# A change to a kernel

A Trainium2 kernel in Tile. Each change is traced through the code before it is run; then its result is given, and at the end why.

## The inputs

From the reference program:

~~~python
D_MODEL = 1024
BATCH = 1
SEQ = 512
DEPTH = 1
MEM_LEN = 256
MLA_HEADS = 8
QK_NOPE = 64
QK_ROPE = 32
V_HEAD = 64
Q_LORA = 256
KV_LORA = 256
ROPE_THETA = 10000.0
Q_BLOCK = 128
S5_GROUP_CH = 16
S5_WIDTH = 512
S5_GROUPS = S5_WIDTH // S5_GROUP_CH
S5_STATE = 64
DT_MIN = 1e-3
DT_MAX = 1e-1
XATTN_HEADS = 4
XATTN_HEAD_DIM = 128
N_EXPERTS = 64
TOP_K = 8
N_EXPERT_GROUPS = 8
TOPK_GROUPS = 4
EXPERT_FF = 256
SHARED_FF = 256
ROUTED_SCALE = 2.5
MOE_BLOCK = 128
LN_EPS = 1e-5
RMS_EPS = 1e-6
DEEPNORM_ALPHA = (2.0 * DEPTH) ** 0.25
DEEPNORM_BETA = (8.0 * DEPTH) ** -0.25
IN_SIZES = (Q_LORA, KV_LORA, QK_ROPE, S5_WIDTH, D_MODEL, D_MODEL)
IN_WIDTH = sum(IN_SIZES)
IN_OFFSETS = tuple(int(v) for v in np.cumsum(IN_SIZES)[:-1])
_first_inputs = first_inputs
_narrow_inputs = first_inputs
D_MIX = D_MODEL
D_A = D_MIX // 2
D_B = D_MIX - D_A
HEAD_DIM = 64
H_A = D_A // HEAD_DIM
H_B = D_B // HEAD_DIM
N_KV = 2
GQA = H_B // N_KV
D_KV = N_KV * HEAD_DIM
CHUNK = 128
N_GATES = 3
def setup_inputs(seed=0):
    out = dict(first_inputs(seed))
    for name, value in second_inputs(seed + 1).items():
        if name != "x":
            out[name + "_2"] = value
    return out
def setup_inputs(seed=0):
    import zlib
    import numpy as np
    out = dict(_drawn_inputs(seed))
    spreads = {}
    factors = {}
    for name, (base, spread) in spreads.items():
        noise = np.random.default_rng([zlib.crc32(name.encode()), seed]).standard_normal(out[name].shape)
        drawn = base * np.exp(spread * noise) if base else spread * noise
        out[name] = __import__('jax').numpy.asarray(drawn.astype(out[name].dtype))
    for name, factor in factors.items():
        out[name] = (out[name] * factor).astype(out[name].dtype)
    return out
~~~

## The kernel

This version passes the check below. Parts that the changes do not touch are left out, as marked.

~~~python
import math
from contextlib import ExitStack
import numpy as np
import concourse.bass as bass
import concourse.tile as tile
from concourse import mybir
from concourse._compat import with_exitstack
from concourse.masks import make_identity
F = mybir.dt.float32
R = mybir.dt.float32r
BF = mybir.dt.bfloat16
I32 = mybir.dt.int32
U32 = mybir.dt.uint32
AF = mybir.ActivationFunctionType
OP = mybir.AluOpType
# ... lines 16 to 19 left out
D = 1024
KD = D // P
# ... lines 22 to 25 left out
        self.tiles = [t.rearrange("p (c n) -> p c n", c=4) for t in tiles]
# ... lines 27 to 32 left out
class Rows:
    def __init__(self, net, pool):
        self.tiles = [pool.tile([P, D], F, tag=f"x{t}", name=net.name("x"), bufs=1) for t in range(NT)]
    def __getitem__(self, key):
        return self.tiles[key[1]][(key[0], key[2] if len(key) > 2 else slice(None))]
class Net:
# ... lines 39 to 74 left out
        self.ps = self.pst.enter_context(self.tc.tile_pool(name="ps", bufs=1, space=bass.MemoryType.PSUM,
                                                           reuse_waits="tile"))
# ... lines 77 to 79 left out
        return self.ps.tile([P, 512], F, tag=tag, name=self.name(tag), bufs=self.psb[tag])
# ... lines 81 to 84 left out
    def pool(self, name, bufs=1, side="left"):
# ... lines 86 to 88 left out
    def split(self, src, hi, lo, scale=None, eng=None):
        nc = self.nc
        if scale is None:
            first = nc.scalar.copy(hi, src)
            return first, (eng or nc.vector).tensor_tensor(lo, src, hi.bitcast(F), op=OP.subtract)
        else:
            nc.scalar.activation(hi, src, AF.Copy, scale=scale)
            nc.vector.scalar_tensor_tensor(lo, src, scale, hi.bitcast(F), op0=OP.mult, op1=OP.subtract)
    def set_wp(self, pool, ch, raw, hl, rawpool=None, rch=None):
        self.wp, self.CH, self.nraw, self.nhl, self.wslot = pool, ch, raw, hl, -1
        self.wrp, self.RCH = rawpool or pool, rch or ch
    def ring(self, name, raw, n):
        st = ExitStack()
        pools = [st.enter_context(self.tc.tile_pool(name=f"{name}{i}", bufs=1, side="right", reuse_waits="tile"))
                 for i in range(n + 1)]
        self.set_wp(pools[1:], 1024, raw, 2 * n, rawpool=pools[0])
        return st
    def wraw(self, parts, C, N):
        raw = self.wrp.tile([P, self.RCH], F, tag="raw", name=self.name("raw"), bufs=self.nraw)
        r = raw[:, :C * N].rearrange("p (c n) -> p c n", c=C)
        for src, cs, ns in (parts if isinstance(parts, list) else [(parts, slice(None), slice(None))]):
# ... lines 110 to 118 left out
    def wtiles(self, C, N, ring=None):
        if ring:
            hi, lo = ring(), ring()
        elif isinstance(self.wp, list):
            i = self.wslot = (self.wslot + 1) % (2 * len(self.wp))
            hi, lo = (self.wp[i // 2].tile([P, self.CH], R, tag=f"w{n}{i}", name=self.name("w" + n), bufs=1)
                      for n in ("hi", "lo"))
        else:
            hi = self.wp.tile([P, self.CH], R, tag="whi", name=self.name("whi"), bufs=self.nhl)
            lo = self.wp.tile([P, self.CH], R, tag="wlo", name=self.name("wlo"), bufs=self.nhl)
        f = lambda t: t[:, :C * N].rearrange("p (c n) -> p c n", c=C)
        return f(hi), f(lo)
    def wload(self, parts, C, N, ring=None, eng=None):
        raw = self.wraw(parts, C, N)
        hi, lo = self.wtiles(C, N, ring)
        m = lambda t: t.rearrange("p c n -> p (c n)")
        self.split(m(raw), m(hi), m(lo), eng=eng)
# ... lines 136 to 178 left out
        for nb in nb_list:
# ... lines 180 to 224 left out
    def layer_norm(self, z, g, b, out, pool, part=0, stats=None, banks=None):
        nc = self.nc
        r, ve, _ = stats or self.ln_stats([banks or z])[0]
        if banks:
            for i in range(2):
                nc.scalar.activation(z[:, i * 512:(i + 1) * 512], banks[i], AF.Identity, scale=r, bias=ve)
        else:
            nc.scalar.activation(z, z, AF.Identity, scale=r, bias=ve)
        for eng, cs in ((nc.vector, slice(0, D - part)), (nc.gpsimd, slice(D - part, D))):
# ... lines 234 to 236 left out
    def to_T(self, x, hi, lo, t, nchunk=KD):
        nc = self.nc
        ts = slice(t * P, (t + 1) * P)
        for c0 in range(0, nchunk, 4):
# ... lines 241 to 244 left out
            last = self.split(pt[:, :n, :], hi[:, c0:c0 + n, ts], lo[:, c0:c0 + n, ts])
        return last
# ... lines 247 to 276 left out
    def sincos_small(self, x, sh, pool):
# ... lines 278 to 315 left out
        e.tensor_tensor(cn, cn, t, op=OP.subtract)
# ... lines 317 to 342 left out
    def s5_params(self, p, tmp, loads):
# ... lines 344 to 370 left out
        def cmul(xr, xi, yr, yi, orr=None, oi=None, eng=e):
# ... lines 372 to 374 left out
            eng.tensor_tensor(orr, orr, t, op=OP.subtract)
# ... lines 376 to 394 left out
        e.tensor_tensor(ci, ci, t, op=OP.subtract)
# ... lines 396 to 405 left out
        cs = p.tile([P, 16, P], F, name="s5cos")
# ... lines 407 to 412 left out
        while m < P:
# ... lines 414 to 418 left out
            g.tensor_tensor(cs[:, :, hi], cs[:, :, hi], t1[:, :, lo], op=OP.subtract)
# ... lines 420 to 425 left out
        hs = [(slice(0, 64), slice(0, 16)), (slice(64, 128), slice(16, 32))]
# ... lines 427 to 430 left out
        for i, (x, y, op) in enumerate(((0, 1, OP.subtract), (1, 0, OP.add))):
# ... lines 432 to 439 left out
        def blocks(out, src, scale=1.0, eng=None):
            for ps_, hh in hs:
# ... lines 442 to 447 left out
        for k in range(1, 5):
            kr, ki = pw[k]
            for i in range(2):
# ... lines 451 to 453 left out
                e.tensor_tensor(w1, w1, w2_, op=OP.add if i else OP.subtract)
                blocks(G[i][:, :, k], w1, -1.0 if i else 1.0)
        for j in range(3):
            kr, ki = pw[3 - j]
            for i in range(2):
# ... lines 459 to 461 left out
                e.tensor_tensor(EBc[i][:, :, j], w1, w2_, op=OP.add if i else OP.subtract)
# ... lines 463 to 501 left out
    def s5_main(self, Uc, prm, p, yT):
        nc = self.nc
        e = nc.vector
        for q0 in range(0, 16, 4):
# ... lines 506 to 527 left out
            e.tensor_tensor(zi, zi, t2, op=OP.subtract)
# ... lines 529 to 536 left out
            e.tensor_tensor(xr[:, :, 1:], t1[:, :, :P - 1], t2[:, :, :P - 1], op=OP.subtract)
# ... lines 538 to 600 left out
    def attn_run(self, heads, pool, nkb=NT, causal=True, lag=None, ptb=2, fill=(), every=2, pooln=None):
# ... lines 602 to 610 left out
        at = every if callable(every) else lambda left: (nf - left) * every
# ... lines 612 to 624 left out
        def back(h, qb):
            mx, pf, n = st.pop((id(h), qb))
            if qb == 0:
                h["PT"] = [pool.tile([P, st_q * (NT - 1) + nkb, P], R, tag=f"PT{i}", name=self.name("PT"), bufs=ptb)
# ... lines 629 to 641 left out
        def out(h):
            po = h["po"]()
            PT = h["PT"]
            for kb in range(nkb):
                q0 = kb if causal else 0
                bl = slice(st_q * q0 + kb, st_q * (NT - 1) + kb + 1, st_q)
                self.mm3(po[:, q0 * P:], h["v"](kb), (PT[0][:, bl], PT[1][:, bl]),
                         h.get("first", True) and kb == 0, h.get("last", True) and kb == nkb - 1)
# ... lines 650 to 661 left out
    def lat_norm(self, xT, lat, gbc, pool):
        nc = self.nc
        def ev(t, nb, ps):
            jk = pool.tile([P, 512], F, tag="lj", name=self.name("lj"), bufs=2)
            ss = self.sm.tile([P, 2], F, tag="lss", name=self.name("lss"))
            for i in range(2):
                nc.scalar.activation(jk[:, i * 256:(i + 1) * 256], ps[:, i * 256:(i + 1) * 256], AF.Square,
# ... lines 669 to 671 left out
            for i in range(2):
                cs = slice(i * 256, (i + 1) * 256)
                nc.vector.scalar_tensor_tensor(jk[:, cs], ps[:, cs], r[:, i:i + 1], gbc[:, cs], op0=OP.mult,
                                               op1=OP.mult)
            self.to_T(jk, lat[0], lat[1], t, 4)
        self.proj_tok(xT, KD, self.a["w_in"][0], [0], ev)
    def mla(self, lat, kr, cosT, sinT, oT, pool, fill):
        nc, a = self.nc, self.a
        e = nc.vector
        V = [pool.tile([P, NT, 512], R, name=f"mV{i}") for i in range(2)]
        kt = [[pool.tile([96, S], R, name=f"mk{i}_{j}") for j in range(2)] for i in range(4)]
        wq = [pool.tile([P, 2, 512], R, name=f"wq{i}") for i in range(2)]
        wk = [pool.tile([P, 2, 512], R, name=f"wk{i}") for i in range(2)]
# ... lines 685 to 724 left out
        def pair(p2):
            pq = fchunk(wq, p2, 0)
            for h in (2 * p2, 2 * p2 + 1):
                q = qs[h] = [pool.tile([96, S], R, tag=f"mq{i}", name=self.name("mq"), bufs=3) for i in range(2)]
                hs = slice((h % 2) * 64, (h % 2) * 64 + 64)
                self.split(pq[hs], q[0][0:64], q[1][0:64], scale)
# ... lines 731 to 735 left out
                e.tensor_tensor(q[1][64:96], rs[64:96], q[0][64:96].bitcast(F), op=OP.subtract)
            pk = fchunk(wk, p2, 2)
            for h in (2 * p2, 2 * p2 + 1):
                hs = slice((h % 2) * 64, (h % 2) * 64 + 64)
                k = kt[h % 4]
                self.split(pk[hs], k[0][0:64], k[1][0:64])
# ... lines 742 to 753 left out
    def block1(self):
# ... lines 755 to 761 left out
        kr = [b1.tile([96, S], R, name=f"kr{i}") for i in range(2)]
# ... lines 763 to 765 left out
        lat = [lp.tile([P, 4, S], R, name=f"lat{i}") for i in range(2)]
# ... lines 767 to 769 left out
        xT = [px.tile([P, KD, S], R, name=f"xT{i}") for i in range(2)]
# ... lines 771 to 779 left out
        for t in range(NT):
            src = a["x"][0, t * P:(t + 1) * P, :]
            if t < 2:
                xt = Uc.rearrange("p q j f -> p (q j f)")[:, t * D:(t + 1) * D]
                nc.sync.dma_start(xt, src)
            else:
                xt = self.wraw(src.rearrange("p (c n) -> p c n", c=1), 1, D)[:, 0]
            last = self.to_T(xt, xT[0], xT[1], t)
# ... lines 788 to 796 left out
        with tc.issue_after(last[0].ins), tc.issue_after(last[1].ins):
# ... lines 798 to 805 left out
        ps = self.acc()
# ... lines 807 to 820 left out
        yT = [yp.tile([P, 4, S], R, name=f"yT{i}") for i in range(2)]
# ... lines 822 to 828 left out
        self.set_ps(at=3, tr=2, po=1, acc=2)
        mgs, mg = self.pool("mg")
        oT = [mg.tile([P, 4, S], R, name=f"oT{i}") for i in range(2)]
# ... lines 832 to 834 left out
        def glu(f):
            cs = slice(f * P, (f + 1) * P)
            c2 = slice(D + f * P, D + (f + 1) * P)
# ... lines 838 to 860 left out
        kT = [kv.tile([P, 4, 256], R, name=f"xk{i}") for i in range(2)]
        V = [kv.tile([P, 2, 512], R, name=f"xv{i}") for i in range(2)]
        w1s = self.ring("w1c", 4, 4)
        mrs, mr = self.pool("mrg")
        mrg = [mr.tile([P, KD, S], R, name=f"mrg{i}") for i in range(2)]
# ... lines 866 to 881 left out
        def rows(nm):
            t = ln.tile([P, D], F, tag=nm[-2:], name=self.name(nm), bufs=1)
            src = a[nm][0]
            nc.sync.dma_start(t, bass.AP(tensor=src.tensor, offset=src.offset, ap=[[0, P], [1, D]]))
# ... lines 886 to 908 left out
    def mem_kv(self, kT, V, mp, rows):
        nc, a = self.nc, self.a
        g, b = rows("mem_ln_g"), rows("mem_ln_b")
        mT = [mp.tile([P, KD, 256], R, name=f"mT{i}") for i in range(2)]
        for t in range(2):
            z = mp.tile([P, D], F, name=f"mz{t}")
# ... lines 915 to 924 left out
    def xattn(self, x1, kT, V, done, w1):
# ... lines 926 to 928 left out
        self.xt = lambda: xtp.tile([P, 2048], R, tag="xt", name=self.name("xt"), bufs=4)
        self.mcs, self.mc = self.pool("mc")
        self.gx = lambda i, dt=F, n=P: self.mc.tile([n, D], dt, tag=f"gx{i}", name=self.name("gx"), bufs=1)
        wr = self.wraw(a["w_router"][0].rearrange("(c p) n -> p c n", p=P), KD, 64)
        wrs = self.gx(2, R).rearrange("p (i c n) -> p i c n", i=2, c=KD)
        wrs = [wrs[:, i] for i in range(2)]
        self.split(wr, wrs[0], wrs[1])
        g, b = self.gx(0), self.gx(1)
        for tl, nm in ((g, "ln2_g"), (b, "ln2_b")):
            src = a[nm][0]
            nc.scalar.dma_start(tl, bass.AP(tensor=src.tensor, offset=src.offset, ap=[[0, P], [1, D]]))
        self.hls, hlp = self.pool("whl0")
        qs_, qp = self.pool("xq")
        qT = [qp.tile([P, 4, S], R, name=f"xqT{i}") for i in range(2)]
        self.table = self.dram.tile([S, self.TR, D], F, name="table")
# ... lines 944 to 955 left out
        self.set_ps(at=3, tr=2, po=1, acc=2)
# ... lines 957 to 991 left out
    def route(self, lg, pool, tmp):
        nc, a = self.nc, self.a
        e = nc.vector
        E = 64
        TE = [P, NT, E]
        bias = self.row(tmp, a["router_bias"][0], E, "rbias")
        sc = tmp.tile(TE, F, name="sc")
        nc.scalar.activation(sc, lg[:, :NT * E].rearrange("p (t e) -> p t e", t=NT), AF.Sigmoid)
# ... lines 1000 to 1069 left out
        off = tmp.tile([P, E], F, name="roff")
# ... lines 1071 to 1079 left out
        vals = pool.tile([P, NT, E, 7], BF, name="vals")
# ... lines 1081 to 1083 left out
        nc.gpsimd.tensor_copy(vals[:, :, :, 0], pi[:, :, None].to_broadcast([P, NT, E]))
# ... lines 1085 to 1088 left out
        e.tensor_tensor(W, W, vals[:, :, :, 3], op=OP.subtract)
        e.tensor_copy(vals[:, :, :, 4], W)
        e.tensor_tensor(W, W, vals[:, :, :, 4], op=OP.subtract)
        e.tensor_copy(vals[:, :, :, 5], W)
        cnt = pool.tile([P, E + 1], F, name="rcnt")
        e.tensor_copy(cnt[:, :E], off)
        e.tensor_reduce(cnt[:, E:], off, axis=AX.X, op=OP.max)
        cnti = pool.tile([P, E + 1], I32, name="rcnti")
# ... lines 1097 to 1100 left out
    def slot_steps(self, rk, vals, iota, n, pool, eng):
        nc = self.nc
        C = self.CAP
        idx, row = (pool.tile([C, n], I32, tag=x, name=self.name(x), bufs=3) for x in ("idx", "rowi"))
        w = pool.tile([C, n], F, tag="wsl", name=self.name("wsl"), bufs=3)
        ps = self.bank("lg")
# ... lines 1107 to 1128 left out
    def gather(self, gx, idx, pool, x2d, bufs=2):
        nc = self.nc
        C = self.CAP
        nc.gpsimd.indirect_dma_start(out=gx, out_offset=None, in_=x2d,
                                     in_offset=bass.IndirectOffsetOnAxis(ap=idx, axis=0),
                                     bounds_check=S - 1, oob_is_err=False)
        gT = [pool.tile([P, KD, C], R, tag=f"gT{i}", name=self.name("gT"), bufs=bufs) for i in range(2)]
        def turn(*halves):
            for c0 in halves or (0, 4):
                pt = self.trp()[:, :4 * C].rearrange("p (c n) -> p c n", c=4)
                for c in range(4):
                    nc.tensor.transpose(pt[:, c], gx[:, (c0 + c) * P:(c0 + c + 1) * P], self.ident[:C, :C])
# ... lines 1141 to 1143 left out
    def gated(self, gT, wgu, pool, between={}):
        nc = self.nc
        C = gT[0].shape[2]
        ps = self.acc()
# ... lines 1148 to 1156 left out
    def down(self, sg, wdn, pool, evac, by=2):
        self.down_of(self.turn_rows(sg, pool, by), wdn, evac)
    def turn_rows(self, sg, pool, by=2):
        nc = self.nc
        C = sg.shape[0]
# ... lines 1162 to 1165 left out
        aT = [pool.tile([P, 2, C], R, tag=f"aT{i}{C}", name=self.name("aT"), bufs=2) for i in range(2)]
        self.split(pt, aT[0], aT[1])
        return aT
    def down_of(self, aT, wdn, evac):
        C = aT[0].shape[2]
        hi, lo = wdn
        for nb in range(2):
# ... lines 1173 to 1184 left out
    def moe_overflow(self, rk, vals, cnt, iota, gx, table, x2d, wge, wde):
        nc, tc = self.nc, self.tc
        C = self.CAP
        wgu = [self.wtiles(4, 512) for _ in range(2)]
        wdn = [self.xt().rearrange("p (c n) -> p c n", c=2) for _ in range(2)]
        raw = self.wrp.tile([P, self.RCH], F, tag="raw", name=self.name("raw"), bufs=self.nraw)
        most = nc.values_load(cnt[0:1, 64:65], min_val=0, max_val=S)
        with tc.If(most > C):
            with tc.For_i(0, 64, 1) as i:
                with tc.tile_pool(name="ov", bufs=1) as op_:
# ... lines 1195 to 1204 left out
                    for b in range(1, -(-S // C)):
# ... lines 1206 to 1209 left out
                        gT = self.gather(gx, idx, op_, x2d, 1)()
                        self.scatter(self.turn_rows(self.gated(gT, wgu, op_), op_), row, w, wdn, table, gx)
    def moe(self, x2, xT, lg):
        nc, a, tc = self.nc, self.a, self.tc
        e = nc.vector
        E = 64
        C = self.CAP
        x2d = self.dram.tile([S, D], F, name="x2d")
# ... lines 1218 to 1221 left out
        self.pslot, self.nslot = cp.tile([P, 1], F, name="pslot"), cp.tile([P, 1], F, name="nslot")
        nc.gpsimd.iota(self.pslot, pattern=[[0, 1]], base=S, channel_multiplier=1,
                       allow_small_or_imprecise_dtypes=True)
        nc.gpsimd.iota(self.nslot, pattern=[[0, 1]], base=0, channel_multiplier=-1,
                       allow_small_or_imprecise_dtypes=True)
        hls, hlp = self.pool("whl1", side="right")
        rws, rwp = self.pool("wraw", side="right")
        self.set_wp(self.hlp + [hlp], 2048, self.MRAW, 4, rawpool=rwp)
        self.wslot = 1
        xs, xp = self.pool("x2T")
        wgu, wdn = self.shw, self.wload(a["w_sh_down"][0].rearrange("(c p) n -> p c n", p=P), 2, D, eng=nc.gpsimd)
        for t in range(NT):
            xo = self.gx(t % 2, F, P)
            nc.gpsimd.tensor_copy(xo.rearrange("p (c q) -> p c q", c=KD), x2[:, t].rearrange("p (q c) -> p c q", c=KD))
            nc.gpsimd.dma_start(x2d[t * P:(t + 1) * P], xo)
        routing = self.route(lg, cp, xp)
        next(routing)
        sgs = {}
        def shared(i):
            if i < NT:
                sgs[i] = self.gated(xT[i], wgu, xp)
            if i > 0:
                def evac(nb, ps, t=i - 1):
                    cs = slice(nb * 512, (nb + 1) * 512)
                    e.scalar_tensor_tensor(x2[:, t, cs], x2[:, t, cs], ALPHA, ps, op0=OP.mult, op1=OP.add)
                self.down(sgs.pop(i - 1), wdn, xp, evac, by=1)
                nc.gpsimd.dma_start(self.table[(i - 1) * P:i * P, self.TR - 1], x2[:, i - 1])
        for i in range(self.SH):
            shared(i)
        rk, vals, cnt = next(routing)
        NB = 4
        sl, steps = {}, {}
        def step(i):
            b = i // NB
            if i < E:
                if i % NB == 0:
                    steps[b] = self.slot_steps(lambda j: rk[:, :, b * NB + j:b * NB + j + 1],
                                               lambda t, j: vals[:, t, b * NB + j], iota, NB, cp, nc.vector)
                sl[b] = next(steps[b])
        LEAD = 2 * NB - 1
        for i in range(LEAD):
            step(i)
        for i in range(self.SH, NT + 1):
            shared(i)
        xs.close()
        gx = [self.gx(i, F, C) for i in range(3)]
        for t in gx:
            nc.gpsimd.memset(t, 0.0)
        wge, wde = a["w_exp_gu"][0], a["w_exp_down"][0]
        turn, gTs, raws, wgs, wds, sgs = {}, {}, {}, {}, {}, {}
        def load(i):
            if i < E:
                ge = wge[i].rearrange("(p c) n -> p c n", c=KD)
                raws[i] = [self.wraw(ge[:, k0:k0 + 4], 4, 512) for k0 in (0, 4)]
                raws[i].append(self.wraw(wde[i].rearrange("(p c) n -> p c n", c=2), 2, D))
        load(0)
        load(1)
        self.moe_overflow(rk, vals, cnt, iota, gx[0], table, x2d[:, :], wge, wde)
        ep_s, ep = self.pool("ex")
        def sel(i):
            idx, w, _, row = sl[i // NB]
            return [x[:, i % NB:i % NB + 1] for x in (idx, row, w)]
        def fetch(i):
            if i < E:
                turn[i] = self.gather(gx[i % 3], sel(i)[0], ep, x2d[:, :])
        def rows(i, *halves):
            if i < E:
                gTs[i] = turn[i](*halves)
        def weights(i):
            if i < E:
                m = lambda t: t.rearrange("p c n -> p (c n)")
                wgs[i] = [self.wtiles(4, 512) for _ in range(2)]
                wds[i] = self.wtiles(2, D, self.xt)
                for r, (hi, lo) in zip(raws.pop(i), wgs[i] + [wds[i]]):
                    self.split(m(r), m(hi), m(lo))
                load(i + 2)
        fetch(0)
        fetch(1)
        weights(0)
        rows(0)
# ... lines 1302 to 1308 stand in the diff
                self.scatter(aTs.pop(i), *sel(i)[1:], wds.pop(i), table, y)
                return
            yh, yl = held[i]
            w = sel(i)[2]
# ... lines 1313 to 1319 stand in the diff
            fetch(i + 2)
            between = {3: lambda: rows(i + 1, 0), 5: lambda: rows(i + 1, 4)}
            if i:
                between[1] = lambda: turned(i - 1)
            sgs[i] = self.gated(gTs.pop(i), wgs.pop(i), ep, between)
            weights(i + 1)
            if i:
                back(i - 1)
        w_in = a["w_in_2"][0].rearrange("(c p) n -> p c n", p=P)
        pre = [t.bitcast(F) for _ in range(2) for t in self.wtiles(4, 512)]
        fl = lambda t: t.rearrange("p c n -> p (c n)")
        wv = [fl(pre[2])[:, :7 * 280].rearrange("p (c n) -> p c n", c=7), fl(pre[3])[:, :280].rearrange("p (c n) -> p c n", c=1)]
        for r, ks in zip(wv, (slice(0, 7), slice(7, 8))):
            nc.sync.dma_start(r[:, :, 0:P], w_in[:, ks, 1920:2048])
            nc.sync.dma_start(r[:, :, P:280], w_in[:, ks, 2176:2328])
# ... lines 1335 to 1342 stand in the diff
            part[t, j] = tile.rearrange("p (r n) -> p r n", r=2)
            nc.sync.dma_start(part[t, j], self.table[t * P:(t + 1) * P, j:j + 2])
        ring = lambda: self.wrp.tile([P, self.RCH], F, tag="raw", name=self.name("row"), bufs=self.nraw)
        for t in range(2):
            nc.sync.dma_start(x3[:, t], self.table[t * P:(t + 1) * P, 8])
            for j in ((4, 6, 0, 2) if t == 0 else (0, 2, 4, 6)):
                read(t, j, ring())
            if t == 0:
                for u in (2, 3):
                    nc.sync.dma_start(x3[:, u], self.table[u * P:(u + 1) * P, 8])
        turned(E - 2)
        back(E - 2)
        sgs[E - 1] = self.gated(gTs.pop(E - 1), wgs.pop(E - 1), ep)
        tok = self.gx(0, F, C)[:, :S]
        nc.gpsimd.iota(tok, pattern=[[1, S]], base=0, channel_multiplier=0, allow_small_or_imprecise_dtypes=True)
        ones = {}
        for i in range(E - self.HELD, E):
            o = ep.tile([P, KD, C], R, tag=f"gT{i % 2}", name=self.name("one"), bufs=2)
            ones[i] = o.rearrange("p k c -> p (k c)")[:C, :S]
            e.tensor_scalar(ones[i], tok, sl[i // NB][2][:, i % NB:i % NB + 1], None, op0=OP.is_equal)
        turned(E - 1)
        back(E - 1)
        self.set_ps(acc=5, tr=3)
        banks = {}
        for t in range(NT):
            banks[t] = [self.trp() if t == 3 or (t, nb) == (2, 1) else self.acc() for nb in range(2)]
            for i in held:
                for nb in range(2):
                    for y in held[i]:
                        nc.tensor.matmul(banks[t][nb], ones[i][:, t * P:(t + 1) * P], y[:, nb * 512:(nb + 1) * 512],
                                         start=i == E - self.HELD and y is held[i][0],
                                         stop=t > 1 and i == E - 1 and y is held[i][1])
        def add_v(t, js):
# ... lines 1376 to 1382 stand in the diff
                r = part.pop((t, j))
                for jj in range(2):
                    for nb in range(2):
                        nc.tensor.matmul(ps[nb], self.ident, r[:, jj, nb * 512:(nb + 1) * 512],
# ... lines 1387 to 1399 stand in the diff
        self.hls.close()
        self.mcs.close()
        self.xts.close()
        def ln3(pool, places):
            g, b = self.row(pool, a["ln3_g"][0], D, "ln3g"), self.row(pool, a["ln3_b"][0], D, "ln3b")
            for t, j in ((2, 0), (2, 2), (2, 4), (2, 6), (3, 0), (3, 2)):
                read(t, j, places.pop(0)())
            def norm(t):
                self.layer_norm(x3[:, t], g, b, x3[:, t], pool, 256 if t else 0, banks=banks.pop(t))
            def rows_v():
                add_v(2, (0, 2, 4))
                for j in (4, 6):
                    read(3, j, places.pop(0)())
                add_v(3, (0, 2, 4))
            def rows_t():
                for t in (2, 3):
                    banks[t] = [self.acc() for _ in range(2)]
                    add_t(t, (6,), True)
            return norm, rows_v, rows_t
        return x3, ln3, (wv, pre[:2])
    def rms_tile(self, x, n, g, out, pool, eps=1e-6, jk=None):
        nc = self.nc
        if jk is None:
            jk = pool.tile([P, n], F, tag=f"rj{n}", name=self.name("rj"), bufs=1)
        ss = self.sm.tile([P, 1], F, tag="rss", name=self.name("rss"))
# ... lines 1425 to 1431 stand in the diff
        pr = pool.tile([16, P], F, name=self.name("cpr"))
        nc.scalar.dma_start(pr, a[posn][0].rearrange("(r w) d -> r (w d)", w=2))
        pt = self.trp()
        nc.tensor.transpose(pt[:, :16], pr, self.ident[:16, :16])
        pos = pool.tile([P, 16], F, name=self.name("cps"))
        e.tensor_copy(pos, pt[:, :16])
        B = pool.tile([P, 16, 2, 32], F, name=self.name("cB"))
        nc.gpsimd.memset(B[:, :, :, 31:32], 0.0)
        kc = pool.tile([P, S + 16], F, tag="ckc", name=self.name("ckc"), bufs=1)
        nc.scalar.copy(kc[:, :S], ps)
        for par in range(2):
            pp = slice(par * 64, par * 64 + 64)
            for kv in range(2):
                src = kc[kv * 64:kv * 64 + 64, :S].rearrange("p (n r w) -> p r n w", r=8, w=2)
                for half in range(2):
                    nc.scalar.copy(B[pp, half * 8:half * 8 + 8, kv, 0:31], src[:, :, half:half + 31, par])
        for kv in range(2):
            e.tensor_tensor(B[:, :, kv, 0:31], B[:, :, kv, 0:31], pos[:, :, None].to_broadcast([P, 16, 31]), op=OP.add)
        def rest():
            ph = self.acc()
            w1 = a[w1n][0]
            for c in range(4):
                src = w1[c * 512:(c + 1) * 512].rearrange("(c p) n -> p c n", p=P)
                if c % 2:
                    raw = pool.tile([P, 4, 256], F, tag="craw", name=self.name("craw"), bufs=2)
                    nc.sync.dma_start(raw, src)
                else:
                    raw = self.wraw(src, 4, 256)
                for k in range(4):
                    rp = c * 4 + k
                    nc.tensor.matmul(ph[:64, :256], B[:, rp].rearrange("p k n -> p (k n)"), raw[:, k], start=rp == 0,
                                     stop=rp == 15)
            hd = pool.tile([64, 256], F, tag="chd", name=self.name("chd"), bufs=1)
            nc.scalar.activation(hd, ph[:64, :256], AF.Gelu_apprx_tanh)
            pt = self.trp()
            for c in range(2):
                nc.tensor.transpose(pt[:, c * 64:(c + 1) * 64], hd[:, c * P:(c + 1) * P], self.ident[:64, :64])
            w2 = pool.tile([P, 2, 2, 64], F, tag="cw2", name=self.name("cw2"), bufs=1)
            for j in range(2):
                nc.scalar.dma_start(w2[:, :, j], a[w2n][0].rearrange("(c p) d -> p c d", p=P))
            po = self.trp()
            if kind == "k":
                hT = pool.tile([P, 2, 64], F, tag="chT", name=self.name("chT"), bufs=1)
                e.tensor_copy(hT, pt[:, :128].rearrange("p (c n) -> p c n", c=2))
                for c in range(2):
                    nc.tensor.matmul(po[:, :64], w2[:, c].rearrange("p j d -> p (j d)"), hT[:, c], start=c == 0, stop=c == 1)
                hi, lo = dst
                v = po[:, :64].rearrange("p (k n) -> p k n", k=2)
                nc.scalar.copy(hi, v)
                e.tensor_tensor(lo, v, hi.bitcast(F), op=OP.subtract)
                return
            hT = pool.tile([P, S + 16], F, tag="ckc", name=self.name("chV"), bufs=1)[:, :S]
            hT = hT.rearrange("p (c k r n) -> p c k r n", c=2, k=2, r=4)
            for c in range(2):
                e.tensor_copy(hT[:, c], pt[:, c * 64:(c + 1) * 64].rearrange("p (k n) -> p k n", k=2)[:, :, None, :]
                              .to_broadcast([P, 2, 4, 32]))
            for kv in range(2):
                for c in range(2):
                    nc.tensor.matmul(po[:, kv * 64:(kv + 1) * 64], hT[:, c, kv].rearrange("p r n -> p (r n)"), w2[:, c, 0],
                                     start=c == 0, stop=c == 1)
            for g in range(4):
                rows = slice(g * 32, (g + 1) * 32)
                e.tensor_copy(dst[rows, g], po[rows, :128].rearrange("p (k d) -> p k d", k=2))
        return rest
    def block2(self, x3, out, pre, first):
        nc, a, tc = self.nc, self.a, self.tc
        e = nc.vector
        A = lambda n: a[n + "_2"]
        w_in = A("w_in")[0]
        hs_, hp = self.pool("h2", side="right")
        hT = [hp.tile([P, KD, S], R, name=f"hT{i}") for i in range(2)]
        w1s, w1 = self.pool("w3", side="right")
        self.set_wp(w1, 1024, 3, 4)
        wvs, wvp = self.pool("wvg", side="right")
        wv = [wvp.tile([P, KD, 280], R, name=f"wvg{i}") for i in range(2)]
        def begin():
            for r, ks in zip(first[0], (slice(0, 7), slice(7, 8))):
                self.split(r, wv[0][:, ks], wv[1][:, ks], eng=nc.gpsimd)
            wu = []
            for k in range(0, KD, 2):
                hi, lo = self.wtiles(2, 512)
                self.split(first[1][k // 4][:, k % 4:k % 4 + 2], hi, lo, eng=nc.gpsimd)
                wu.append((hi, lo))
            return wu
        wu = begin()
        obs, ob = self.pool("oB")
        big = lambda p, n: lambda dt=F: p.tile([P, 4 * S], dt, tag=n, name=self.name(n), bufs=1)
        oB0, oB1 = big(ob, "oB0"), big(ob, "oB1")
        ssq = ob.tile([P, NT], F, name="ssq")
        cs_, cp = self.pool("b2")
        cm = cp.tile([P, NT, 32], BF, name="cmask")
        cmf = cp.tile([P, NT, 32], F, name="cmaskf")
        nc.gpsimd.memset(cmf, 0.0)
        nc.gpsimd.affine_select(cmf, cmf, pattern=[[P, NT], [-16, 32]], compare_op=OP.is_ge, fill=NEG, base=-31,
                                channel_multiplier=1)
        nc.gpsimd.memset(cmf[:, :, 31:32], NEG)
        nc.gpsimd.tensor_copy(cm, cmf)
        rv = cp.tile([P, NT], F, name="rowvis")
        nc.gpsimd.memset(rv, 1.0)
        nc.gpsimd.affine_select(rv, rv, pattern=[[P, NT]], compare_op=OP.is_ge, fill=0.0, base=-31,
                                channel_multiplier=1)
        QSa, QSb, KHt, KLt = (big(cp, n) for n in ("QSa", "QSb", "KH", "KL"))
        VV = [cp.tile([P, NT, 256], R, name=f"VV{i}") for i in range(2)]
        gate = cp.tile([P, NT, 24], F, name="gate")
        kch = cp.tile([P, 2, 32], R, name="kch2")
        kcl = cp.tile([P, 2, 32], R, name="kcl2")
        vcr = cp.tile([P, 4, 2, 64], F, name="vcr2")
        nc.gpsimd.memset(vcr, 0.0)
        bsT = cp.tile([P, 8], F, name="bsT")
        gb_ = self.row(cp, A("gate_b")[0], 24, "gateb")
        gms, gm = self.pool("gm")
        ug = gm.tile([P, NT, 512], F, name="ug")
        wsT = gm.tile([P, 8, P], F, name="wsT")
        obT = gm.tile([P, 4], F, name="obT")
        gs_, gp = self.pool("nrm")
        gw = self.row(gp, A("norm_mix_w")[0], D, "gmix")
        norm, rows_v, rows_t = pre(gp, [oB0, oB1, QSa, QSb, KHt, KLt, oB0, oB1])
# ... lines 1549 to 1557 stand in the diff
            self.to_T(hs.pop(t), hT[0], hT[1], t)
# ... lines 1559 to 1565 stand in the diff
            pv, pu = self.acc(), self.acc()
            for k in range(KD):
                self.mm3(pv[:, :280], (hT[0][:, k, ts], hT[1][:, k, ts]), (wv[0][:, k], wv[1][:, k]), k == 0, k == KD - 1)
            self.split(pv[:, :256], VV[0][:, t], VV[1][:, t])
            e.tensor_tensor(gate[:, t], pv[:, 256:280], gb_, op=OP.add)
            for k in range(KD):
                w = [x[:, k % 2] for x in wu[k // 2]]
                self.mm3(pu, (hT[0][:, k, ts], hT[1][:, k, ts]), w, k == 0, k == KD - 1)
            nc.scalar.activation(ug[:, t], pu, AF.Gelu_apprx_tanh)
            if t == 1:
                rows_t()
                hs[2] = normed(2)
        q4 = lambda f: f(R).rearrange("p (h s) -> p h s", h=4)
        oB = [q4(oB0), q4(oB1)]
        QS = [v[:, h] for v in (q4(QSa), q4(QSb)) for h in range(4)]
        KH, KL = ([[v[:, 2 * b + n] for n in range(2)] for b in range(2)] for v in (q4(KHt), q4(KLt)))
        wsr = self.wraw(A("gmlp_ws")[0].rearrange("h t s -> t h s"), 8, P)
        nc.gpsimd.affine_select(wsr, wsr, pattern=[[0, 8], [-1, P]], compare_op=OP.is_ge, fill=0.0, base=0,
                                channel_multiplier=1)
        bsr = gp.tile([8, P], F, name="bsr")
        nc.scalar.dma_start(bsr, A("gmlp_bs")[0])
        obr = gp.tile([4, P], F, name="obr")
        nc.scalar.dma_start(obr, A("out_norm_b_w")[0].rearrange("(c p) -> c p", p=P))
        for g4 in range(2):
            pt = self.trp()
            for i in range(4):
                nc.tensor.transpose(pt[:, i * P:(i + 1) * P], wsr[:, g4 * 4 + i], self.ident)
            nc.scalar.copy(wsT[:, g4 * 4:g4 * 4 + 4].rearrange("p h n -> p (h n)"), pt)
        pt = self.trp()
        nc.tensor.transpose(pt[:, 0:8], bsr, self.ident[:8, :8])
        nc.tensor.transpose(pt[:, 8:12], obr, self.ident[:4, :4])
        e.tensor_copy(bsT, pt[:, 0:8])
        e.tensor_copy(obT, pt[:, 8:12])
        gs_.close()
        wvs.close()
        g2s, gm = self.pool("gm2")
        vn = gm.tile([P, NT, 512], F, name="vn")
        gnw = self.row(gm, A("gmlp_norm_w")[0], 512, "gnw")
        ona = self.row(gm, A("out_norm_a_w")[0], 512, "ona")
        gs_, gp = self.pool("cmp")
        rest = {}
        def ev_c(f, ps):
            n = "kv"[f - 12]
            rest[n] = self.compress(ps, f"cmp_pos_{n}_2", f"cmp_{n}_w1_2", f"cmp_{n}_w2_2", gp, n,
                                    (kch, kcl) if f == 12 else vcr)
        def ev_k(f, ps):
            b = 0 if f == 14 else 1
            for n in range(2):
                rows = slice(n * 64, n * 64 + 64)
                for c in (slice(0, 64), slice(64, P)):
                    self.split(ps[rows], KH[b][n][c], KL[b][n][c])
        sc = 64.0 ** -0.5
        def ev_q(f, ps):
            for j in range(2):
                h = (f - 8) * 2 + j
                rows = slice(j * 64, j * 64 + 64)
                nc.scalar.activation(QS[h][0:64], ps[rows], AF.Copy, scale=sc)
                e.scalar_tensor_tensor(QS[h][64:128], ps[rows], sc, QS[h][0:64].bitcast(F), op0=OP.mult,
                                       op1=OP.subtract)
        def ev_v(t, nb, ps):
            vg = gp.tile([P, 512], F, tag="vg", name=self.name("vg"), bufs=2)
            nc.scalar.activation(vg, ps, AF.Gelu_apprx_tanh)
            self.rms_tile(vg, 512, gnw, vn[:, t], gp)
        def spatial(h2):
            ps = self.acc()
            for i in range(2):
                h = 2 * h2 + i
                nc.tensor.matmul(ps[:, i * 256:(i + 1) * 256], wsT[:, h], vn[:, :, h * 64:(h + 1) * 64], start=True,
                                 stop=True)
            for i in range(2):
                h = 2 * h2 + i
                hc = slice(h * 64, (h + 1) * 64)
                e.scalar_tensor_tensor(ug[:, :, hc], ps[:, i * 256:(i + 1) * 256].rearrange("p (c d) -> p c d", c=4),
                                       bsT[:, h:h + 1], ug[:, :, hc], op0=OP.add, op1=OP.mult)
        self.proj_tok(hT, KD, w_in, [1], ev_v)
        self.proj_feat(hT, KD, w_in, [12, 13], ev_c)
        self.proj_feat(hT, KD, w_in, [14], ev_k)
        for h2 in range(4):
            spatial(h2)
        self.proj_feat(hT, KD, w_in, [16], ev_k)
        rest["k"]()
        rest["v"]()
        for t in range(NT):
            self.rms_tile(ug[:, t], 512, ona, vn[:, t], gp)
# ... lines 1650 to 1660 left out
        def queries(f):
            self.set_wp(wqp, 1024, 1, 2)
            self.proj_feat(hT, KD, w_in, [f], ev_q)
            if f == 11:
# ... lines 1665 to 1667 left out
                later["mixA"] = [mx.tile([P, 4, S], R, name=f"mixA{i}") for i in range(2)]
# ... lines 1669 to 1678 left out
        def out_a(t):
            out_half(t, 0, later["mixA"], later["wo"],
                     lambda cs, ps: e.tensor_tensor(x3[:, t, cs], x3[:, t, cs], ps, op=OP.add))
# ... lines 1682 to 1685 left out
        def compressed(n):
# ... lines 1687 to 1699 left out
            e.tensor_tensor(pc, v, mx[:, :, None].to_broadcast([P, 16, 32]), op=OP.subtract)
# ... lines 1701 to 1719 left out
        for h in range(8):
# ... lines 1721 to 1727 left out
            def done(po, n=n, g=g, rows=rows, pair=pair):
# ... lines 1729 to 1732 left out
                e.scalar_tensor_tensor(oB[1][rows, pair], po, gcol, oB[0][rows, pair].bitcast(F), op0=OP.mult,
                                       op1=OP.subtract)
            for b in range(2):
# ... lines 1736 to 1738 left out
                heads.append(dict(
                    scores=scores, po=po_, first=b == 0, last=False, done=done if b else lambda po: None,
# ... lines 1741 to 1759 left out
        hT = [hp.tile([P, KD, S], R, name=f"h3T{i}") for i in range(2)]
# ... lines 1761 to 1765 left out
        gs_, gp = self.pool("nrm2")
        gw = self.row(gp, A("norm_ffn_w")[0], D, "gffn")
        for t in range(NT):
            out_half(t, 1, oB, wob,
                     lambda cs, ps: e.scalar_tensor_tensor(x3[:, t, cs], ps, ssq[:, t:t + 1], x3[:, t, cs], op0=OP.mult,
                                                           op1=OP.add))
            h = gp.tile([P, D], F, tag="hn", name=self.name("hn"), bufs=2)
            self.rms_tile(x3[:, t], D, gw, h, gp)
# ... lines 1774 to 1780 left out
        fw = self.row(fp, a["final_norm_w_2"], D, "fnw")
        wg, wu, wd = A("w_gate")[0], A("w_up")[0], A("w_down")[0]
        for f0, nf in ((0, 12), (12, 10)):
            hT2 = [fp.tile([P, 12, S], R, tag=f"aT{i}", name=self.name("aT"), bufs=1) for i in range(2)]
# ... lines 1785 to 1799 left out
            def ev(t, nb, ps):
                cs = slice(nb * 512, (nb + 1) * 512)
                e.tensor_tensor(x3[:, t, cs], x3[:, t, cs], ps, op=OP.add)
                if nb == 1 and f0:
                    o = fp.tile([P, D], F, tag="on", name=self.name("on"), bufs=1)
                    self.rms_tile(x3[:, t], D, fw, o, fp)
# ... lines 1806 to 1840 left out
~~~

## The check

Each version is built for the chip and then run in the instruction-level simulator with its race detector on. The run must end, and the outputs must be finite and agree with the reference within bounds. A version can fail by a data race, a semaphore race, a deadlock, NaN or inf, wrong values, a read of memory that it has not written, or a refusal by the build. The simulator fills memory that was never written with NaN and refuses most reads of bytes that still belong to an earlier tile. Tile gives a tile its slot at its first write; tiles of one tag take their slots in the order in which the code first writes them, while other ready work may be reordered; a deadlock over slots is found when the kernel is built.

## Change 1, to the kernel above

~~~diff
--- before.py
+++ after.py
@@ -1302,7 +1302,7 @@
         aTs = {}
         def turned(i):
             aTs[i] = self.turn_rows(sgs.pop(i), ep)
-        held = {}
+        held, last = {}, {}
         def back(i):
             if i < E - self.HELD:
                 y = self.x1p.tile([C, D], F, tag=f"x{i % NT}", name=self.name("y"), bufs=1)
@@ -1313,7 +1313,7 @@
             def evac(nb, ps):
                 cs = slice(nb * 512, (nb + 1) * 512)
                 nc.scalar.activation(yh[:, cs], ps, AF.Copy, scale=w)
-                e.scalar_tensor_tensor(yl[:, cs], ps, w, yh[:, cs].bitcast(F), op0=OP.mult, op1=OP.subtract)
+                last["y"] = e.scalar_tensor_tensor(yl[:, cs], ps, w, yh[:, cs].bitcast(F), op0=OP.mult, op1=OP.subtract)
             self.down_of(aTs.pop(i), wds.pop(i), evac)
         for i in range(E - 1):
             step(i + LEAD)
@@ -1335,8 +1335,8 @@
         for i in range(2):
             nc.sync.dma_start(pre[i], w_in[:, 4 * i:4 * i + 4, 0:512])
         y = self.wrp.tile([P, 2 * D], R, tag="raw", name=self.name("y"), bufs=self.nraw)
-        held[E - 2] = y[:C, :D], y[:C, D:]
-        held[E - 1] = self.gx(1, R, C), self.gx(2, R, C)
+        held[E - 2] = self.gx(1, R, C), self.gx(2, R, C)
+        held[E - 1] = y[:C, :D], y[:C, D:]
         x3 = Rows(self, self.x1p)
         part = {}
         def read(t, j, tile):
@@ -1376,7 +1376,8 @@
             for j in js:
                 r = part.pop((t, j))
                 for jj in range(2):
-                    e.tensor_tensor(x3[:, t], x3[:, t], r[:, jj], op=OP.add)
+                    i = e.tensor_tensor(x3[:, t], x3[:, t], r[:, jj], op=OP.add)
+            return i
         def add_t(t, js, first=False):
             ps = banks[t]
             for j in js:
@@ -1387,13 +1388,17 @@
                                          start=first and (j, jj) == (js[0], 0), stop=False)
             for nb in range(2):
                 nc.tensor.matmul(ps[nb], self.ident, x3[:, t, nb * 512:(nb + 1) * 512], start=False, stop=True)
-        for t in range(2):
-            add_v(t, (0, 2))
-            add_t(t, (4, 6))
-        for t in (2, 3):
-            for nb in range(2):
-                cs = slice(nb * 512, (nb + 1) * 512)
-                e.tensor_tensor(x3[:, t, cs], x3[:, t, cs], banks[t][nb], op=OP.add)
+        with tc.issue_after(last["y"].ins):
+            i = add_v(0, (0, 2))
+            add_t(0, (4, 6))
+        with tc.issue_after(i.ins):
+            for t in (2, 3):
+                for nb in range(2):
+                    cs = slice(nb * 512, (nb + 1) * 512)
+                    i = e.tensor_tensor(x3[:, t, cs], x3[:, t, cs], banks[t][nb], op=OP.add)
+        with tc.issue_after(i.ins):
+            add_v(1, (0, 2))
+            add_t(1, (4, 6))
         ep_s.close()
         rws.close()
         hls.close()
@@ -1425,7 +1430,7 @@
         nc.scalar.activation(jk, x, AF.Square, accum_out=ss)
         nc.vector.tensor_scalar(ss, ss, 1.0 / n, eps, op0=OP.mult, op1=OP.add)
         r = self.rsqrt(ss, 1)
-        nc.vector.scalar_tensor_tensor(out, x, r[:, 0:1], g, op0=OP.mult, op1=OP.mult)
+        return nc.vector.scalar_tensor_tensor(out, x, r[:, 0:1], g, op0=OP.mult, op1=OP.mult)
     def compress(self, ps, posn, w1n, w2n, pool, kind, dst):
         nc, a = self.nc, self.a
         e = nc.vector
@@ -1549,9 +1554,9 @@
         def normed(t):
             norm(t)
             h = gp.tile([P, D], F, tag="hn", name=self.name("hn"), bufs=2)
-            self.rms_tile(x3[:, t], D, gw, h, gp, jk=wsT.rearrange("p h n -> p (h n)"))
+            last[t] = self.rms_tile(x3[:, t], D, gw, h, gp, jk=wsT.rearrange("p h n -> p (h n)"))
             return h
-        hs = {}
+        hs, last = {}, {}
         with tc.high_priority():
             hs[0] = normed(0)
         for t in range(NT):
@@ -1559,7 +1564,8 @@
             if t == 0:
                 hs[1] = normed(1)
             elif t == 1:
-                rows_v()
+                with tc.issue_after(last[1].ins):
+                    rows_v()
             elif t == 2:
                 hs[3] = normed(3)
             ts = slice(t * P, (t + 1) * P)
~~~

### Trace

1. The hunks in order.
- H1: adds a dict `last` beside `held`.
- H2: `evac` in `back` stores its VectorE instruction in `last["y"]`; operands unchanged.
- H3: swaps the held buffers. `held[E-2]` becomes tags gx1, gx2 (pool `mc`, bufs=1); `held[E-1]` becomes the two halves of `y` (tag "raw", bufs=`nraw`).
- H4: `add_v` returns its last add.
- H5: the tail is reordered into three `issue_after` blocks: tile 0, the PSUM adds for t=2,3, tile 1. It touches `x3`, `part`, `banks` (tags acc, tr).
- H6: `rms_tile` returns its last instruction.
- H7: `normed` stores that in a `last` of `block2`.
- H8: `rows_v()` goes behind `last[1]`.

2. Names. `held` has keys 62 and 63, so HELD is 2. `back(62)` and `back(63)` each call `evac` for nb=0,1, so `last["y"]` is the nb=1 instruction of expert 63 when H5 reads it. In `block2`, `hs, last = {}, {}` follows the def of `normed` but precedes `normed(0)`; `last[1]` is set at t=0 and read at t=1. In `moe`, `i` is rebound to an instruction; every closure printed takes `i` as a parameter, and `for i in held` has ended. All names are bound before use.

3. H3, tags gx1 and gx2. Order of first writes is now `back(E-2)`, written before `self.gated(gTs.pop(E - 1), ...)`. Who still holds gx1 and gx2? `fetch(i)` gathers into `gx[i % 3]`: 61 into gx1, 62 into gx2, 63 into gx0. The loop runs i=0..62. Trip 60 turns rows 61, trip 61 fetches 63 and turns rows 62, trip 62 turns rows 63 from gx0 and runs `back(61)`. `fetch(64)` is cut by `if i < E`. So the last readers of the old gx1 and gx2 are transposes traced in trips 60 and 61, ahead of `back(62)`. The new tiles get released slots, and no later line uses `gx[1]` or `gx[2]`. `back(61)` has 61 < 62 and scatters from `x1p`, not from gx.

4. A loop to i=62 plus `turned(E - 2)`, `back(E - 2)`, `self.gated(gTs.pop(E - 1)...)` after it would repeat expert 62 only if the loop's `back` reached it. With `range(E - 1)`, trip 62 gates expert 62 and backs 61; the tail backs 62, gates 63, backs 63. The count agrees with step 3.

5. H3, tag "raw". First writes in code order after the loop: `ring()` reads r1..r4 for t=0 (j=4,6,0,2), r5..r8 for t=1 (j=0,2,4,6), then `y`. That order is the same in both versions; `y` moves only from `back(62)` to `back(63)`. The readers of r1..r8 are `add_v`/`add_t`. `add_t(0)` accumulates with `start=False` into `banks[0]`, after the matmuls that read `y`. If `y` had to take a slot from a row read by `add_t`, that is a cycle. If from a row read by `add_v`, the old version could free it, since `add_v` depended only on `x3` and `r`.

6. The value of MRAW is left out. Bounds from the code: the loop keeps up to two experts of three raw tiles in flight, each 2048 fp32 = 8 KiB per partition. Nine tiles of the tag (eight rows and `y`) appear in the tail. Nine slots would be 72 KiB, beside four `xt` tiles (32 KiB), weight hi/lo rings of 2048 fp32 each, `x1p` (16 KiB) and gx (12 KiB). With fewer than nine slots, later tiles wait for releases.

7. Run the old version with n < 9 slots under the rule that one tag is first written in code order. `y` is ninth and needs 9−n releases, from rows not depending on `y`. Free of `y` in the old code: r3, r4 (`add_v(0)`), r5, r6 (`add_v(1)`). r1, r2 hold until `add_t(0)`. With n=6: r1..r6 placed, r3, r4 released to r7, r8, r5 released to `y`; it would pass. This needs care: is "code order" the order of the tile() call or of the write? `y = self.wrp.tile(...)` is called before the rows, but the slot is given at the first write, which is after them.

8. The new version with n < 9. `with tc.issue_after(last["y"].ins): i = add_v(0, (0, 2))` puts the VectorE adds of tile 0 behind the last write of `yl`, and `yl` is now `y[:C, D:]`. `add_v(1)` is chained behind through `i`. So every reader of r1..r8 follows a write of `y`, no row can be released before `y` holds a slot, and `y` is ninth in write order. With n < 9 this is a slot cycle; with n ≥ 9 there is none. The edge alone might make this cycle even without H3, if `back(63)` has to wait for `back(62)`.

9. Evidence on n in printed lines. The read order `(4, 6, 0, 2) if t == 0 else (0, 2, 4, 6)` and the placing of the `x3[:, u]` loads between the two groups are tuned for queue order, and fit either case. `moe_overflow` takes one more raw tile after `load(0)`, `load(1)` have written six; those six are read only by `weights(0)`, `weights(1)` after the `If` block. A conditional block is scheduled as a unit, and if all the splits of `weights` come after it, the overflow tile needs a seventh slot: likely n ≥ 7. n = 7 or 8 gives the cycle; n ≥ 9 removes it.

10. Space test for n. Weight ring: `self.wtiles` uses `2 * len(self.wp)` indices, each hi and lo of 8 KiB; with two pools, 4 × 2 × 8 = 64 KiB. Then xt 32, x 16, gx 12, gT 2 tags × 2 bufs × KD × C × 4 B, at most 16, sum 140 KiB, plus `vals` 4×64×7×2 = 3.5 KiB, `rk`, aT and small tiles. The Trainium skill, SBUF — State Buffer, gives about 208 KiB usable per partition. n=7 brings 196 KiB, n=8 204, n=9 212 before the small tiles. The sum rests on `len(self.wp)` and C, both unprinted; a smaller C trims a few KiB. It leans to n < 9. The likely minimum of 7 from step 9 matches what fits.

11. H5, PSUM. `set_ps(acc=5, tr=3)`: banks[0], banks[1] take four acc, banks[2] one acc and one tr, banks[3] two tr; eight banks, unchanged. Each accumulation group has its own bank, and start/stop flags stay. The adds for t=2,3 read stopped groups, one PSUM input each. Each `x3[:, t]` sees the same sums; no numeric change.

12. H8. `last[1]` ends `normed(1)`, traced before `rows_v`; the edge points backward. `rows_v` frees oB0/oB1 for its own `read(3, j, ...)` after `add_v(2, ...)`; `normed(1)` needs none of those. That edge closes without a cycle.

13. Weighing. H3's gx side, H5's PSUM use and H8 are sound. The new edge makes all eight row tiles and `y` live together, nine slots of tag "raw". The printed lines make a slot count of 7 or more likely, and the space sum leaves little room for nine. The forecast is a slot deadlock found at build; a pass follows if MRAW is nine or more.

Verdict before the run: it deadlocks (chance of passing: 42 in 100).

### Result

The version deadlocked.

~~~text
DeadlockException: Deadlock detected!
Tile row_2571_12534 (needed by I-12535, InstDMACopy from kernel.py::1344) is waiting for a slot of tag 'raw' of pool 'wraw' (bufs=7); all of that tag's slots are held by row_2564_12517, row_2565_12519, row_2566_12521, row_2567_12523, row_2568_12528, row_2569_12530, row_2570_12532.
Tile oB0_2637_12962 (needed by I-12963, InstDMACopy from kernel.py::1344) is waiting for a slot of tag 'oB0' of pool 'oB' (bufs=1); all of that tag's slots are held by oB0_2603_12778.
Tile oB1_2638_12964 (needed by I-12965, InstDMACopy from kernel.py::1344) is waiting for a slot of tag 'oB1' of pool 'oB' (bufs=1); all of that tag's slots are held by oB1_2604_12780.
If the tiles on a line above must be live at the same time, raise bufs= for their tag or give some of them another tag.
  line 1843, in kernel: with tile.TileContext(nc) as tc:
~~~

## Trying a fix

Step 8 found it. With bufs=7, row_2564 to row_2570 hold every slot; row_2571 is the eighth row, and `y` is ninth. Two releases must precede expert 63's write; only `add_v(0)` can supply them, so its edge must start at expert 62, whose buffers are gx1 and gx2.

~~~diff
--- before.py
+++ after.py
@@ -1314,5 +1314,5 @@
                 cs = slice(nb * 512, (nb + 1) * 512)
                 nc.scalar.activation(yh[:, cs], ps, AF.Copy, scale=w)
-                last["y"] = e.scalar_tensor_tensor(yl[:, cs], ps, w, yh[:, cs].bitcast(F), op0=OP.mult, op1=OP.subtract)
+                last[i] = e.scalar_tensor_tensor(yl[:, cs], ps, w, yh[:, cs].bitcast(F), op0=OP.mult, op1=OP.subtract)
             self.down_of(aTs.pop(i), wds.pop(i), evac)
         for i in range(E - 1):
@@ -1389,5 +1389,5 @@
             for nb in range(2):
                 nc.tensor.matmul(ps[nb], self.ident, x3[:, t, nb * 512:(nb + 1) * 512], start=False, stop=True)
-        with tc.issue_after(last["y"].ins):
+        with tc.issue_after(last[E - 2].ins):
             i = add_v(0, (0, 2))
             add_t(0, (4, 6))
~~~

Expert 62 writes gx1 and gx2 without waiting for a row, so `add_v(0)` can run and release its two rows: one slot for the eighth row, one for `y`. Both oB waits lie downstream. Values, tile sizes and slot counts stay the same. The remaining risk is a second cycle or race through the later edges or a left-out line; the printed dependencies show none, so a pass is likely. Chance of passing: 85 in 100.

The patched version passed the check.

The run confirms that starting the edge at expert 62 clears the deadlock; it was not run on a chip. The patch cures the fault for the check. It gives up the order of `add_v(0, (0, 2))` behind expert 63's last evacuation. The cause's "must start at expert 62" is too strong: leaving `add_v(0)` without an edge also frees its rows. No run tested the other hunks alone.

## Why change 1 failed

Tile's rule decides the case: one tag's tiles are first written in code order, and a slot is freed only after its last reader. A reader put by an `issue_after` edge behind a later tile's write therefore cannot release the slot which that write needs. The earlier passing kernel had the same rows and `y`, but `add_v` carried no edge to `y` and could free the slots needed.

On a chip. The build stops while the instructions are being ordered, so no program exists and nothing reaches a chip.

The trace in hindsight. The forecast was right, and step 8 decided it. One clause of step 2 is false: not every printed closure takes `i` as a parameter, since the `between` lambdas, such as `lambda: rows(i + 1, 0)`, capture the `i` of `moe`. They are handed to `self.gated` in their own trip and are not used after the loop, so the later rebinding of `i` does no harm. Steps 6, 9 and 10 rested on the left-out `MRAW`; the message settles it at 7, the likely lower bound of step 9. Step 10's 140 KiB assumed two weight pools and C of 128, both unprinted and still open. Step 8's "even without H3" was a guess, not run: the nb=1 instruction of expert 63 would then write gx2, and its tie to `y` depends on left-out lines. The patched version keeps the gx swap, the bank use and the `last[1]` edge, which agrees with steps 3, 11 and 12 in the simulator.

To carry over. When an `issue_after` edge puts the readers of a tag's tiles behind a write to a later tile of the same tag, count the tiles first written up to and including that one, drop those whose last readers wait neither on that edge nor on the later tile, and compare the count with `bufs`.
